# A change to a kernel

A Trainium2 kernel in Tile for eight cores. Each change is traced through the code before it is run; then its result is given, and at the end why.

## The inputs

From the reference program:

~~~python
D_MODEL = 1024
BATCH = 1
SEQ = 512
DEPTH = 1
HGRN_HEADS = 4
HGRN_HEAD_DIM = 128
HGRN_WIDTH = HGRN_HEADS * HGRN_HEAD_DIM
HGRN_CHUNK = 64
FOX_HEADS = 8
FOX_HEAD_DIM = 64
FOX_WIDTH = FOX_HEADS * FOX_HEAD_DIM
FOX_QBLOCK = 128
PEER_HEADS = 8
PEER_DK = 256
PEER_DK_HALF = PEER_DK // 2
N_KEYS = 128
N_EXPERTS = N_KEYS * N_KEYS
PEER_TOPK = 16
PEER_CHUNK = 128
RMS_EPS = 1e-6
_IN_SIZES = (HGRN_WIDTH, HGRN_WIDTH, HGRN_WIDTH, HGRN_WIDTH,
             FOX_WIDTH, FOX_WIDTH, FOX_WIDTH, FOX_HEADS,
             D_MODEL, D_MODEL)
IN_WIDTH = sum(_IN_SIZES)
IN_SPLITS = tuple(int(v) for v in np.cumsum(_IN_SIZES)[:-1])
kernel_name = "hgrn2_fox_gated_peer_block"
_drawn_inputs = setup_float32
def setup_float32(seed: int = 0) -> dict:
    key = jax.random.key(0)
    ks = jax.random.split(key, 16)
    f32 = jnp.float32
    nrm = lambda k, shape, s: jax.random.normal(k, shape, f32) * s
    return {
        "x": nrm(ks[0], (BATCH, SEQ, D_MODEL), 1.0),
        "norm_mix_w": 1.0 + nrm(ks[1], (DEPTH, D_MODEL), 0.02),
        "w_in": nrm(ks[2], (DEPTH, D_MODEL, IN_WIDTH), D_MODEL ** -0.5),
        "hgrn_lb_logits": nrm(ks[3], (DEPTH + 1, HGRN_WIDTH), 0.5),
        "hgrn_norm_w": 1.0 + nrm(ks[4], (DEPTH, HGRN_WIDTH), 0.02),
        "fox_f_bias": 2.0 + nrm(ks[5], (DEPTH, FOX_HEADS), 0.5),
        "w_branch_hgrn": nrm(ks[6], (DEPTH, HGRN_WIDTH, D_MODEL), HGRN_WIDTH ** -0.5),
        "w_branch_fox": nrm(ks[7], (DEPTH, FOX_WIDTH, D_MODEL), FOX_WIDTH ** -0.5),
        "w_out": nrm(ks[8], (DEPTH, D_MODEL, D_MODEL), D_MODEL ** -0.5),
        "norm_ffn_w": 1.0 + nrm(ks[9], (DEPTH, D_MODEL), 0.02),
        "peer_w_q": nrm(ks[10], (DEPTH, D_MODEL, PEER_HEADS * PEER_DK), D_MODEL ** -0.5),
        "peer_sub_keys": nrm(ks[11], (DEPTH, PEER_HEADS, 2, N_KEYS, PEER_DK_HALF), PEER_DK_HALF ** -0.5),
        "peer_u": nrm(ks[12], (DEPTH, N_EXPERTS, D_MODEL), D_MODEL ** -0.5),
        "peer_v": nrm(ks[13], (DEPTH, N_EXPERTS, D_MODEL), 0.5),
        "norm_final_w": 1.0 + nrm(ks[14], (D_MODEL,), 0.02),
    }
def setup_float32(seed=0):
    import zlib
    import numpy as np
    out = dict(_drawn_inputs(seed))
    spreads = {}
    factors = {'hgrn_norm_w': 3.012, 'norm_final_w': 2.874}
    for name, (base, spread) in spreads.items():
        noise = np.random.default_rng([zlib.crc32(name.encode()), seed]).standard_normal(out[name].shape)
        drawn = base * np.exp(spread * noise) if base else spread * noise
        out[name] = __import__('jax').numpy.asarray(drawn.astype(out[name].dtype))
    for name, factor in factors.items():
        out[name] = (out[name] * factor).astype(out[name].dtype)
    return out
def setup_inputs():
    return {k: jnp.asarray(v).astype(jnp.bfloat16) for k, v in setup_float32(0).items()}
~~~

## The kernel

This version passes the check below. Parts that the changes do not touch are left out, as marked.

~~~python
import concourse.bass as bass
from concourse import mybir
from concourse.kernels.custom_comms.mesh import (
    tile_mesh_allgather_device,
    tile_mesh_alltoall_device,
    tile_mesh_einops_device,
    tile_mesh_reducescatter_device,
)
BF = mybir.dt.bfloat16
F32 = mybir.dt.float32
U32 = mybir.dt.uint32
A = mybir.AluOpType
AF = mybir.ActivationFunctionType
AX = mybir.AxisListType
RG = [list(range(8))]
ALL = ("core_a", "core_b", "hbm")
NQ = 4
def input_shard_spec():
    return {
        "hgrn_lb_logits": (None, ("core_a", "core_b")),
        "hgrn_norm_w": (None, ALL),
        "fox_f_bias": (None, ALL),
        "peer_w_q": (None, None, ALL),
        "peer_sub_keys": (None, ALL, None, None, None),
        "peer_u": (None, ALL, None),
        "peer_v": (None, ALL, None),
    }
def kernel(tc, ins, outs):
    nc = tc.nc
    V, S, G, PE, SP = nc.vector, nc.scalar, nc.gpsimd, nc.tensor, nc.sync
    pid = SP.partition_id()
    x = ins["x"]
    def later(inst, before):
        tc.add_manual_dep(inst.ins, before.ins.name, mybir.DependencyInfo(mybir.DependencyClass.NoSync, mybir.DependencyReason.DATA))
        return inst
    def after_dep(inst, before):
        tc.add_manual_dep(inst.ins, before.ins.name, mybir.DependencyInfo(mybir.DependencyClass.Sync, mybir.DependencyReason.DATA))
# ... lines 38 to 41 left out
    ):
        def bank(dt=F32, tag="mx"):
            n = 512 if dt == F32 else 1024
            return ps.tile([128, n], dt, tag=tag, name=tag, bufs={"mx": 4, "ut": 2, "v": 2}[tag])
        ident = keep.tile([128, 128], BF, name="ident")
        G.memset(ident[:], 1.0)
        G.affine_select(ident[:], ident[:], pattern=[[-1, 128]], compare_op=A.is_equal, fill=0.0, base=0, channel_multiplier=1)
        epst = keep.tile([128, 1], F32, name="epst")
        V.memset(epst[:], 1e-6)
        mhalf = keep.tile([128, 4], F32, name="mhalf")
# ... lines 52 to 56 left out
        mp = peer_cm.__enter__()
        xt = [mp.tile([128, 1024], BF, name=f"x{i}", tag=f"x{i}") for i in range(4)]
        wn8 = mp.tile([8, 128], BF, name="wn8")
# ... lines 60 to 63 left out
        wst = mp.tile([128, 8, 712], BF, name="wst")
        wv = mp.tile([128, 8, 192], BF, name="wv")
        def wcols(off, n):
            return w_in[0, :, bass.ds(off, n)].rearrange("(k p) c -> p k c", p=128)
        head = (pid // 2) * 128
        par = (pid % 2) * 64
        SP.dma_start(out=wst[:, :, 200:328], in_=wcols(head + 512, 128))
        SP.dma_start(out=wst[:, :, 328:456], in_=wcols(head, 128))
        SP.dma_start(out=wst[:, :, 0:64], in_=wcols(pid * 64 + 2560, 64))
        SP.dma_start(out=wst[:, :, 64:65], in_=wcols(pid + 3584, 1))
        SP.dma_start(out=wst[:, :, 72:136], in_=wcols(pid * 64 + 2048, 64))
        SP.dma_start(out=wst[:, :, 136:200], in_=wcols(pid * 64 + 1536, 64))
        SP.dma_start(out=wv[:, :, 0:64], in_=wcols(head + 1088 - par, 64))
        SP.dma_start(out=wv[:, :, 64:128], in_=wcols(pid * 64 + 1024, 64))
        SP.dma_start(out=wv[:, :, 128:192], in_=wcols(pid * 64 + 3072, 64))
        SP.dma_start(out=wst[:, :, 456:584], in_=wcols(pid * 128 + 3592, 128))
        SP.dma_start(out=wst[:, :, 584:712], in_=wcols(pid * 128 + 4616, 128))
        lbt = mp.tile([128, 2], BF, name="lbt")
        S.dma_start(out=lbt[:], in_=ins["hgrn_lb_logits"].rearrange("a c -> c a"))
        nwt = mp.tile([128, 1], BF, name="nwt")
        S.dma_start(out=nwt[64:128, :], in_=ins["hgrn_norm_w"].rearrange("a c -> c a"))
        fbt = mp.tile([128, 1], BF, name="fbt")
        S.dma_start(out=fbt[64:65, :], in_=ins["fox_f_bias"][:, :])
        wq = keep.tile([128, 8, 256], BF, name="wq")
        SP.dma_start(out=wq[:], in_=ins["peer_w_q"][0].rearrange("(k p) n -> p k n", p=128))
        keys = keep.tile([128, 2, 128], BF, name="keys")
        SP.dma_start(out=keys[:], in_=ins["peer_sub_keys"][0, 0].rearrange("a n d -> n a d"))
        ut = keep.tile([128, 8, 2048], BF, name="ut")
        us = []
        def load_u(es, behind=None):
            for e in es:
                u = keep.tile([128, 1024], BF, tag="us", name="us", bufs=9)
                d = SP.dma_start(out=u[:], in_=ins["peer_u"][0, 128 * e:128 * e + 128, :])
                if behind is not None:
                    after_dep(d, behind)
                us.append(u)
        load_u(range(4))
        wab = mp.tile([128, 8, 1024], BF, name="wab")
        SP.dma_start(out=wab[0:64], in_=ins["w_branch_fox"][0].rearrange("(s p) n -> p s n", p=64))
        SP.dma_start(out=wab[64:128], in_=ins["w_branch_hgrn"][0].rearrange("(s p) n -> p s n", p=64))
        wout = mp.tile([128, 8, 1024], BF, name="wout")
        SP.dma_start(out=wout[:], in_=ins["w_out"][0].rearrange("(k p) n -> p k n", p=128))
        xown = mp.tile([128, 512], BF, name="xown")
        wfb = mp.tile([128, 512], BF, name="wfb")
        for hh in range(2):
            for q in range(NQ):
                SP.dma_start(out=xown[64 * hh + q:64 * hh + 64:4, :], in_=x[0, bass.ds(pid * 64 + 16 * q, 16), 512 * hh:512 * hh + 512])
            SP.dma_start(out=wfb[64 * hh:64 * hh + 64, :], in_=ins["norm_ffn_w"][0:1, 512 * hh:512 * hh + 512].partition_broadcast(64))
        load_u(range(4, 9))
        ones = mp.tile([128, 512], BF, name="ones")
        V.memset(ones[:], 1.0)
        pwarm = bank(F32, "v")
        def keep_warm(n):
            for _ in range(n):
                PE.matmul(pwarm[:], lhsT=ones[:, 0:128], rhs=ones[:], start=True, stop=True)
        keep_warm(7)
        xT = mp.tile([128, 8, 512], BF, name="xT")
        ssq = mp.tile([128, 4], F32, name="ssq")
        rst = mp.tile([128, 4], F32, name="rst")
        junk = mp.tile([128, 1024], BF, name="junk")
        identf = mp.tile([128, 128], F32, name="identf")
        fmask = mp.tile([128, 128], BF, name="fmask")
        V.memset(fmask[:], 0.0)
        hmask = mp.tile([128, 128], F32, name="hmask")
        V.memset(hmask[:], 0.0)
        for j in range(4):
            V.memset(hmask[32 * j:32 * j + 32, 32 * j:32 * j + 32], 1.0)
        V.tensor_copy(identf[:], ident[:])
        ident2 = mp.tile([128, 128], BF, name="ident2")
        V.tensor_scalar(ident2[:], ident[:], 2.0, None, op0=A.mult)
        onef = mp.tile([128, 128], F32, name="onef")
        V.memset(onef[:], 1.0)
        pwn = bank(BF, "ut")
        PE.transpose(pwn[:, 0:8], wn8[:], ident[0:8, 0:8])
        wcol = mp.tile([128, 8], BF, name="wcol")
        V.tensor_copy(wcol[:], pwn[:, 0:8])
        pts = []
        for i in range(4):
            S.activation(junk[:], xt[i][:], AF.Square, accum_out=ssq[:, i:i + 1])
            pt = bank(BF)
            for k in range(8):
                PE.transpose(pt[:, 128 * k:128 * k + 128], xt[i][:, 128 * k:128 * k + 128], ident[:])
            keep_warm(1)
            V.tensor_tensor(xT[:, :, 128 * i:128 * i + 128], pt[:].rearrange("p (k t) -> p k t", k=8), wcol[:].unsqueeze(2).to_broadcast([128, 8, 128]), op=A.mult)
        pair = mp.tile([128, 128], F32, name="pair")
        G.tensor_copy(pair[:, 0:64], identf[:, 0:64])
        G.tensor_copy(pair[:, 64:128], identf[:, 64:128])
        G.tensor_copy(pair[64:128, 0:64], identf[64:128, 64:128])
        G.tensor_copy(pair[0:64, 64:128], identf[0:64, 0:64])
        for j in range(4):
            r = slice(32 * j, 32 * j + 32)
            G.affine_select(hmask[r, r], hmask[r, r], pattern=[[1, 32]], compare_op=A.is_ge, fill=0.0, base=0, channel_multiplier=-1)
        G.affine_select(fmask[:], fmask[:], pattern=[[-1, 128]], compare_op=A.is_ge, fill=1e30, base=0, channel_multiplier=1)
        stb = mp.tile([128, 4, 128], BF, name="stb")
        def proj(lo, n, parts=1, tag="mx", behind=None):
            p = bank(F32, tag)
            w = 512 // parts
            for c in range(0, 512, w):
                for k in range(8):
                    mm = PE.matmul(p[0:n, c:c + w], lhsT=wst[:, k, lo:lo + n], rhs=xT[:, k, c:c + w], start=(k == 0), stop=(k == 7))
                    if behind is not None and c + k == 0:
                        later(mm, behind)
            return p
        pf = proj(200, 128, parts=2)
        pq = bank()
        for k in range(4):
            PE.matmul(pq[:], lhsT=wst[:, k, 328:456], rhs=xT[:, k, :], start=(k == 0), stop=False)
        prb = bank(F32, "ut")
        dg = mp.tile([128, 4, 128], F32, name="dg", tag="thf")
        V.tensor_scalar(rst[:], ssq[:], 1.0 / 1024, 1e-6, op0=A.mult, op1=A.add)
        G.tensor_tensor(rst[:], rst[:], mhalf[:], op=A.pow)
        for i in range(4):
            V.tensor_scalar(dg[:, i, :], identf[:], rst[:, i:i + 1], None, op0=A.mult)
            PE.matmul(prb[:, 128 * i:128 * i + 128], lhsT=onef[:], rhs=dg[:, i, :], start=True, stop=True)
        rbc = mp.tile([128, 512], F32, name="rbc")
        S.copy(rbc[:], prb[:])
        for k in range(4, 8):
            PE.matmul(pq[:], lhsT=wst[:, k, 328:456], rhs=xT[:, k, :], start=False, stop=(k == 7))
        lb = mp.tile([128, 4], F32, name="lb")
        V.tensor_tensor(lb[:, 0:1], lbt[:, 0:1], lbt[:, 1:2], op=A.subtract)
        S.activation(lb[:, 1:2], lb[:, 0:1], AF.Tanh, scale=0.5)
        V.tensor_scalar(lb[:, 2:3], lb[:, 1:2], 0.25, 0.75, op0=A.mult, op1=A.add)
        V.tensor_scalar(lb[:, 3:4], lb[:, 1:2], -0.25, 0.25, op0=A.mult, op1=A.add)
        lbA, lbB = lb[:, 2:3], lb[:, 3:4]
        nfb = mp.tile([128, 1], F32, name="nfb")
        V.tensor_scalar(nfb[64:65, :], fbt[64:65, :], -1.0, None, op0=A.mult)
        nlbB = mp.tile([128, 1], F32, name="nlbB")
        V.tensor_scalar(nlbB[:], lbB, -1.0, None, op0=A.mult)
        man.__exit__(None, None, None)
        def perm(ap):
            return ap.rearrange("p (s q t) -> p s q t", s=8, q=4)
        def rs(out, p, lo=0, hi=128, **kw):
            return V.tensor_tensor(out, p[lo:hi, :], rbc[lo:hi, :], op=A.mult)
        thf = mp.tile([128, 512], F32, name="thf", tag="thf")
        rs(thf[:], pf)
        S.activation(thf[:], thf[:], AF.Tanh, scale=0.5)
        sqz = mp.tile([128, 512], F32, name="sqz", tag="sc", bufs=2)
        rs(sqz[:], pq)
        sq = mp.tile([128, 512], BF, name="sq")
        last_silu = S.activation(sq[:], sqz[:], AF.Silu)
        kk = mp.tile([128, 512], BF, name="kk")
        G.tensor_scalar(kk[:], thf[:], nlbB[:], lbB, op0=A.mult, op1=A.add)
        exp_set = later(S.preload_act_table_set("natural_log_exp_and_others"), last_silu)
        lf = mp.tile([128, 512], F32, name="lf", tag="x0")
        i0 = S.activation(lf[:], thf[:], AF.Ln, bias=lbA, scale=lbB)
        later(i0, exp_set)
        L = mp.tile([128, 16, 32], F32, name="L", tag="x1")
        Lscan = V.tensor_tensor_scan(L[:].rearrange("p c t -> p (c t)"), ones[:], lf[:], 0.0, op0=A.mult, op1=A.add)
        Lr = mp.tile([128, 16, 32], F32, name="Lr", tag="x2")
        V.tensor_tensor(Lr[:], L[:], L[:, :, 15:16].to_broadcast([128, 16, 32]), op=A.subtract)
        Lr2 = Lr[:].rearrange("p c t -> p (c t)")
        eq = mp.tile([128, 512], BF, name="eq")
        S.activation(eq[:], Lr2, AF.Exp)
        ek = mp.tile([128, 512], BF, name="ek")
        S.activation(ek[:], Lr2, AF.Exp, scale=-1.0)
        qd = mp.tile([128, 512], BF, name="qd")
        V.tensor_tensor(qd[:], sq[:], eq[:], op=A.mult)
        kd = mp.tile([128, 512], BF, name="kd")
        V.tensor_tensor(kd[:], kk[:], ek[:], op=A.mult)
        Fc = mp.tile([128, 15], F32, name="Fc")
        V.tensor_tensor(Fc[:].unsqueeze(2), L[:, 1:16, 15:16], L[:, 0:15, 15:16], op=A.subtract)
        S.activation(Fc[:], Fc[:], AF.Exp)
        qs = mp.tile([128, 15, 32], BF, name="qs")
        G.tensor_tensor(qs[:], qd[:, 32:512].rearrange("p (c t) -> p c t", c=15), Fc[:].unsqueeze(2).to_broadcast([128, 15, 32]), op=A.mult)
        pk = proj(0, 65)
        zf = mp.tile([128, 2, 512], F32, name="zf")
        z = zf[64:65]
        rs(z[:, 0, :], pk, 64, 65)
        S.activation(z[:, 1, :], z[:, 0, :], AF.Abs, bias=fbt[64:65, :])
        S.activation(z[:, 0, :], z[:, 0, :], AF.Relu, bias=nfb[64:65, :], scale=-1.0)
        fk = mp.tile([64, 512], BF, name="fk")
        rs(fk[:], pk, 0, 64)
        pqg = proj(72, 128)
        fq = mp.tile([64, 512], BF, name="fq")
        later(V.scalar_tensor_tensor(fq[:], pqg[0:64, :], -0.125, rbc[0:64, :], op0=A.mult, op1=A.mult), Lscan)
        gz = mp.tile([128, 512], F32, name="gz")
        V.tensor_tensor(gz[64:128].rearrange("p (s t q) -> p s q t", s=8, q=4), perm(pqg[64:128, :]), perm(rbc[64:128, :]), op=A.mult)
        i1 = S.activation(z[:, 1, :], z[:, 1, :], AF.Exp, scale=-1.0)
        later(i1, exp_set)
        S.activation(z[:, 1, :], z[:, 1, :], AF.Ln, bias=1.0)
        V.tensor_tensor(z[:, 0, :], z[:, 0, :], z[:, 1, :], op=A.add)
        V.tensor_tensor_scan(z[:, 1, :], ones[64:65, :], z[:, 0, :], 0.0, op0=A.mult, op1=A.subtract)
        va = mp.tile([128, 4, 192], BF, name="va")
        vh, vf = va[:, :, 0:128], va[:, :, 128:192]
        for i2 in range(2):
            pv = bank()
            for i in (2 * i2, 2 * i2 + 1):
                o = 192 * (i % 2)
                for k in range(8):
                    PE.matmul(pv[:, o:o + 192], lhsT=xT[:, k, 128 * i:128 * i + 128], rhs=wv[:, k, :], start=(k == 0), stop=(k == 7))
            for i in (2 * i2, 2 * i2 + 1):
                o = 192 * (i % 2)
                S.mul(va[:, i, :], pv[:, o:o + 192], rst[:, i:i + 1])
        ptk = bank(BF)
        for i in range(4):
            PE.transpose(ptk[:, 128 * i:128 * i + 128], kd[:, 128 * i:128 * i + 128], ident[:])
        kdn = mp.tile([128, 512], BF, name="kdn")
        V.tensor_copy(kdn[:], ptk[:, 0:512])
        psc = bank(F32, "ut")
        for i in range(4):
            PE.matmul(psc[:, 128 * i:128 * i + 128], lhsT=kd[:, 128 * i:128 * i + 128], rhs=qd[:, 128 * i:128 * i + 128], start=True, stop=True)
        Q = [None] * 16
        R = [None] * 16
        pkv = [bank() for _ in range(4)]
        for i in range(4):
            for j in range(4):
                r = slice(32 * j, 32 * j + 32)
                kv_end = PE.matmul(pkv[j][:, 128 * i:128 * i + 128], lhsT=kdn[r, 128 * i:128 * i + 128], rhs=vh[r, i, :], start=True, stop=True)
        for i in range(4):
            for j in range(4):
# ... lines 274 to 276 left out
                Q[c] = mp.tile([128, 128], F32, tag="Q", name="Q", bufs=4) if c < 14 else mp.tile([128, 128], BF, name="Q14")
                if c == 0:
                    Q0 = V.tensor_copy(Q[c][:], pkv[0][:, 0:128])
                else:
                    V.scalar_tensor_tensor(Q[c][:], Q[c - 1][:], Fc[:, c - 1:c], pkv[j][:, 128 * i:128 * i + 128], op0=A.mult, op1=A.add)
                R[c] = Q[c]
                if c < 14:
                    R[c] = mp.tile([128, 128], BF, tag="R", name="R", bufs=14)
                    (S.copy if c % 2 else G.tensor_copy)(R[c][:], Q[c][:])
        osq = mp.tile([128, 512], BF, name="osq")
        orr = mp.tile([128, 512], F32, name="orr", tag="thf")
        orp = mp.tile([128, 512], F32, name="orp", tag="x0")
        sg = mp.tile([128, 512], F32, name="sg", tag="x2")
        G.tensor_scalar(sg[64:128, :], gz[64:128, :], -80.0, None, op0=A.max)
        S.activation(sg[64:128, :], sg[64:128, :], AF.Exp, scale=-1.0)
        S.activation(sg[64:128, :], sg[64:128, :], AF.Ln, bias=1.0)
        S.activation(sg[64:128, :], sg[64:128, :], AF.Exp, scale=-1.0)
        G.tensor_tensor(sg[64:128, :], gz[64:128, :], sg[64:128, :], op=A.mult)
        ab = mp.tile([128, 8, 64], BF, name="ab")
        ab4 = ab[:].rearrange("p s (t q) -> p s q t", q=4)
        ot = mp.tile([128, 512], F32, name="ot", tag="x1")
        pcb = bank(F32, "v")
        PE.matmul(pcb[:], lhsT=onef[64:65, :], rhs=z[:, 1, :], start=True, stop=True)
        cb = mp.tile([128, 512], F32, name="cb", tag="x3")
        S.copy(cb[:], pcb[:])
        mxs = mp.tile([128, 16], F32, name="mxs")
        PT = mp.tile([128, 4, 4, 128], BF, name="PT")
        scs = [None] * 4
        def fox_scores(i):
            n = 128 * (i + 1)
            pS = bank(F32, "v")
            PE.matmul(pS[:, 0:n], lhsT=fq[:, 128 * i:n], rhs=fk[:, 0:n], start=True, stop=False)
            PE.matmul(pS[:, n - 128:n], lhsT=ident[:], rhs=fmask[:], start=False, stop=True)
            sc = mp.tile([128, 512], F32, tag="sc", name="sc", bufs=2)
            V.tensor_tensor_reduce(sc[:, 0:n], pS[:, 0:n], cb[:, 0:n], 1.0, 3e38, op0=A.add, op1=A.min, accum_out=mxs[:, i:i + 1])
            scs[i] = sc
        def fox_probs(i):
            n = 128 * (i + 1)
            P = mp.tile([128, 512], BF, tag="P", name="P", bufs=4)
            e = S.activation(P[:, 0:n], scs[i][:, 0:n], AF.Exp, scale=-1.0, bias=mxs[:, i:i + 1], accum_out=mxs[:, 4 + i:5 + i])
            dr = mp.tile([128, 128], BF, tag="dr", name="dr", bufs=2)
            V.reciprocal(mxs[:, 8 + i:9 + i], mxs[:, 4 + i:5 + i])
            V.tensor_scalar(dr[:], ident[:], mxs[:, 8 + i:9 + i], None, op0=A.mult)
            ptp = bank(F32, "ut")
            for j in range(i + 1):
                PE.matmul(ptp[:, 128 * j:128 * j + 128], lhsT=P[:, 128 * j:128 * j + 128], rhs=dr[:], start=True, stop=True)
            (V.tensor_copy if i == 3 else S.copy)(PT[:, 0:i + 1, i, :], ptp[:, 0:n].rearrange("p (j t) -> p j t", t=128))
            return e
        gab = mp.tile([128, 8, 2, 64], BF, name="gab")
        def gate(g):
            pg = proj(456 + 128 * g, 128, tag="ut")
            gc = mp.tile([128, 512], F32, name="gc", tag="gc", bufs=2)
            S.copy(gc[:], pg[:])
            return G.tensor_tensor(gab[:, :, g, :].rearrange("p s (t q) -> p s q t", q=4), perm(gc[:]), perm(rbc[:]), op=A.mult)
# ... lines 331 to 338 left out
        for hh in range(2):
# ... lines 340 to 359 left out
        gr = mp.tile([128, 8, 2, 64], BF, name="gr")
# ... lines 361 to 366 left out
        wqT = keep.tile([128, 2, 1024], BF, name="wqT")
        keyT = keep.tile([128, 2, 128], BF, name="keyT")
        wsc = keep.tile([128, 8, 256], BF, name="wsc")
        def u_tiles(es, on, behind=None, evict_behind=None):
            for e, eng in zip(es, on):
                pu = bank(BF, ("ut", "v")[e % 2])
                for k in range(8):
                    tr = PE.transpose(pu[:, 128 * k:128 * k + 128], us[e][:, 128 * k:128 * k + 128], ident[:])
                    if k == 0 and behind is not None:
                        later(tr, behind)
                pu3 = pu[:].rearrange("p (k n) -> p k n", k=8)
                ev = (V.tensor_copy if eng == "v" else S.copy)(ut[:, :, 128 * e:128 * e + 128], pu3)
                if eng == "s":
                    later(ev, gr_done)
                if evict_behind is not None and evict_behind.ins.engine == ev.ins.engine:
                    later(ev, evict_behind)
        def key_tiles(behind):
            pkT = bank(BF, "ut")
            for p in range(2):
                tr = PE.transpose(pkT[:, 128 * p:128 * p + 128], keys[:, p, :], ident[:])
                if p == 0:
                    later(tr, behind)
            V.tensor_copy(keyT[:].rearrange("p a n -> p (a n)"), pkT[:, 0:256])
            for p in range(2):
                pt = bank(BF, "ut")
                for k in range(8):
                    PE.transpose(pt[:, 128 * k:128 * k + 128], wq[:, k, 128 * p:128 * p + 128], ident[:])
                V.tensor_copy(wqT[:, p, :], pt[:])
        def score_weights(behind, evict_behind):
            for k2 in range(4):
                pw = bank(F32, "ut")
                for kk2 in range(2):
                    k = 2 * k2 + kk2
                    for p in range(2):
                        mm = PE.matmul(pw[:, 256 * kk2 + 128 * p:256 * kk2 + 128 * p + 128], lhsT=wqT[:, p, 128 * k:128 * k + 128], rhs=keyT[:, p, :], start=True, stop=True)
                        if k2 + kk2 + p == 0:
                            later(mm, behind)
                later(S.copy(wsc[:, 2 * k2:2 * k2 + 2, :].rearrange("p k n -> p (k n)"), pw[:]), evict_behind)
        rab = mp.tile([128, 8, 64], BF, name="rab")
        tile_mesh_alltoall_device(tc, rab[:], ab[:], replica_groups=RG)
        gelu_set = later(later(S.preload_act_table_set("gelu_and_others"), ab_done), last_norm)
        gr_done = later(S.activation(gr[:], gr[:], AF.Tanh, scale=0.5), gelu_set)
        u_tiles(range(0, 4), "vvvs", fox_end, ab_last)
        key_tiles(fox_end)
        ph = bank(F32, "v")
        PE.matmul(ph[:], lhsT=ident2[:], rhs=xown[:], start=True, stop=False)
        m1 = mp.tile([128, 8, 64], BF, name="m1")
        m2 = mp.tile([128, 8, 64], BF, name="m2")
        mg = mg0 = None
        for hh in range(2):
            pa, pb = bank(), bank()
            for k in range(4 * hh, 4 * hh + 4):
                o = 64 * (k % 4)
                for s in range(8):
                    PE.matmul(pa[:, o:o + 64], lhsT=wab[64:128, s, 128 * k:128 * k + 128], rhs=rab[64:128, s, :], start=(s == 0), stop=(s == 7))
                    mg0 = mg if k == 0 and s == 1 else mg0
                    mg = PE.matmul(pb[:, o:o + 64], lhsT=wab[0:64, s, 128 * k:128 * k + 128], rhs=rab[0:64, s, :], start=(s == 0), stop=(s == 7))
            ks = slice(4 * hh, 4 * hh + 4)
            V.scalar_tensor_tensor(m1[:, ks, :], gr[:, ks, 0, :], 1.0, pa[:, 0:256].rearrange("p (k t) -> p k t", k=4), op0=A.add, op1=A.mult)
            V.scalar_tensor_tensor(m2[:, ks, :], gr[:, ks, 1, :], 1.0, pb[:, 0:256].rearrange("p (k t) -> p k t", k=4), op0=A.add, op1=A.mult)
            V.tensor_tensor(m1[:, ks, :], m1[:, ks, :], m2[:, ks, :], op=A.add)
        load_u(range(9, 16), mg0)
        h2 = keep.tile([128, 512], F32, name="h2")
        for k in range(8):
            for hh in range(2):
                wo = PE.matmul(ph[64 * hh:64 * hh + 64, :], lhsT=m1[:, k, :], rhs=wout[:, k, 512 * hh:512 * hh + 512], start=False, stop=(k == 7))
        st2 = keep.tile([128, 4], F32, name="st2")
        h2sq = S.activation(junk[:, 0:512], ph[:], AF.Square, scale=0.5, accum_out=st2[:, 0:1])
        u_tiles(range(4, 6), "vs", wo, h2sq)
        pst = bank()
        st_mm = PE.matmul(pst[:, 0:1], lhsT=pair[:], rhs=st2[:, 0:1], start=True, stop=True)
        score_weights(st_mm, h2sq)
        u_tiles(range(6, 8), "vs", st_mm)
        V.tensor_scalar(st2[:, 1:2], pst[:, 0:1], 4.0 / 1024, 4e-6, op0=A.mult, op1=A.add)
        G.tensor_tensor(st2[:, 1:2], st2[:, 1:2], mhalf[:, 0:1], op=A.pow)
        h2d = nc.dram_tensor("h2d", [NQ, 16, 1024], F32)
        h2c = [keep.tile([128, 128], F32, name=f"h2c{q}") for q in range(NQ)]
        xn2 = mp.tile([128, 512], BF, name="xn2")
        V.scalar_tensor_tensor(xn2[:], ph[:], st2[:, 1:2], wfb[:], op0=A.mult, op1=A.mult)
        V.tensor_scalar(h2[:], ph[:], 0.5, None, op0=A.mult)
# ... lines 447 to 449 left out
        x2s = mp.tile([128, 8, 64], BF, name="x2s")
        V.tensor_copy(x2s[:].rearrange("p (h k) t -> p k h t", h=2), pt2[:, 0:512].rearrange("p (k h t) -> p k h t", k=4, h=2))
        x2 = keep.tile([128, 8, 512], BF, name="x2")
        tile_mesh_allgather_device(tc, x2[:].rearrange("p k (r t) -> p k r t", r=8), x2s[:], "R p k t -> S p k R t", replica_groups=RG)
        u_tiles(range(8, 16), "vsvvsvvs", xtr)
        peer_cm.__exit__(None, None, None)
        with tc.sbuf_pool(name="peer", bufs=1, reuse_waits="tile") as pp:
            iot = pp.tile([128, 128, 16], BF, name="iot")
            G.iota(iot[:], pattern=[[1, 128], [0, 16]], base=0, channel_multiplier=0, allow_small_or_imprecise_dtypes=True)
            iob = pp.tile([128, 16], F32, name="iob")
            G.iota(iob[:], pattern=[[1, 16]], base=0, channel_multiplier=0, allow_small_or_imprecise_dtypes=True)
            s0a = pp.tile([128, NQ, 256], F32, name="s0a")
            for q in range(NQ):
                pss2 = bank()
                for k in range(8):
                    mm = PE.matmul(pss2[:, 0:256], lhsT=x2[:, k, q::4], rhs=wsc[:, k, :], start=(k == 0), stop=(k == 7))
                    first_mm = mm if q + k == 0 else first_mm
                S.copy(s0a[:, q, :], pss2[:, 0:256])
            vt = pp.tile([128, 16, 1024], BF, name="vt")
            for q in range(NQ):
                for hh in range(2):
                    d = SP.dma_start(out=h2d[q][:, 512 * hh:512 * hh + 512], in_=h2[64 * hh + q:64 * hh + 64:4, :])
                    after_dep(d, first_mm)
            for q in range(NQ):
                S.dma_start(out=h2c[q][:], in_=h2d[q].rearrange("t (b n) -> (t b) n", b=8))
            cidx = [None] * NQ
            def topk(q):
                s0 = s0a[:, q].rearrange("p (a n) -> p a n", a=2)
                s1 = pp.tile([128, 2, 128], F32, tag="s1", name="s1", bufs=1)
                vv = pp.tile([128, 2, 16], F32, tag="vv", name="vv", bufs=2)
                ix = pp.tile([128, 2, 16], U32, tag="ix", name="ix", bufs=2)
                two = range(2)
                for p in two:
                    V.max(vv[:, p, 0:8], s0[:, p, :])
                for p in two:
                    V.match_replace(s1[:, p, :], vv[:, p, 0:8], s0[:, p, :], -3e38)
                for p in two:
                    V.max(vv[:, p, 8:16], s1[:, p, :])
                for p in two:
                    V.max_index(ix[:, p, 0:8], vv[:, p, 0:8], s0[:, p, :])
                ca = pp.tile([128, 16, 16], F32, tag="ca", name="ca", bufs=1)
                V.tensor_tensor(ca[:], vv[:, 0, :].unsqueeze(2).to_broadcast([128, 16, 16]), vv[:, 1:2, :].to_broadcast([128, 16, 16]), op=A.add)
                for p in two:
                    V.max_index(ix[:, p, 8:16], vv[:, p, 8:16], s1[:, p, :])
                ixf = pp.tile([128, 2, 16], BF, tag="ixf", name="ixf", bufs=2)
                ca2 = ca[:].rearrange("p a b -> p (a b)")
                cb2 = pp.tile([128, 256], F32, tag="cb2", name="cb2", bufs=1)
                tv = pp.tile([128, 16], F32, tag="tv", name="tv", bufs=2)
                ti = pp.tile([128, 16], U32, tag="ti", name="ti", bufs=2)
                gt = pp.tile([128, 3, 16], F32, tag="gt", name="gt", bufs=2)
                gs = pp.tile([128, 2], F32, tag="gs", name="gs", bufs=2)
                V.max(tv[:, 0:8], ca2)
                V.tensor_copy(ixf[:], ix[:])
                V.match_replace(cb2[:], tv[:, 0:8], ca2, -3e38)
                V.max_index(ti[:, 0:8], tv[:, 0:8], ca2)
                V.max(tv[:, 8:16], cb2[:])
                jk = pp.tile([128, 2, 16], U32, tag="jk", name="jk", bufs=2)
                V.max_index(ti[:, 8:16], tv[:, 8:16], cb2[:])
                V.tensor_scalar(gt[:, 0, :], tv[:], tv[:, 0:1], None, op0=A.subtract)
                S.activation(gt[:, 0, :], gt[:, 0, :], AF.Tanh, scale=0.5)
                V.tensor_scalar(jk[:, 0, :], ti[:], 4, None, op0=A.logical_shift_right)
                V.tensor_scalar(jk[:, 1, :], ti[:], 15, None, op0=A.bitwise_and)
                eqt = pp.tile([128, 2, 16, 16], BF, tag="eqt", name="eqt", bufs=1)
                co = pp.tile([128, 3, 16], BF, tag="co", name="co", bufs=2)
                V.tensor_tensor(eqt[:], jk[:].unsqueeze(3).to_broadcast([128, 2, 16, 16]), iob[:].unsqueeze(1).unsqueeze(1).to_broadcast([128, 2, 16, 16]), op=A.is_equal)
                V.tensor_scalar(gt[:, 1, :], gt[:, 0, :], -1.0, 1.0, op0=A.mult, op1=A.add)
                V.tensor_tensor(eqt[:], eqt[:], ixf[:].unsqueeze(2).to_broadcast([128, 2, 16, 16]), op=A.mult)
                V.reciprocal(gt[:, 1, :], gt[:, 1, :])
                with nc.allow_low_precision(reason="exact small integers, one nonzero term each"):
                    V.tensor_reduce(co[:, 0:2, :], eqt[:], axis=AX.X, op=A.add)
                V.scalar_tensor_tensor(gt[:, 2, :], gt[:, 0, :], 1.0, gt[:, 1, :], op0=A.add, op1=A.mult)
                V.tensor_reduce(gs[:, 0:1], gt[:, 2, :], axis=AX.X, op=A.add)
                V.reciprocal(gs[:, 1:2], gs[:, 0:1])
                V.tensor_scalar(co[:, 2, :], gt[:, 2, :], gs[:, 1:2], None, op0=A.mult)
                rc = pp.tile([16, 8, 48], BF, tag="rc", name="rc", bufs=2)
                tile_mesh_einops_device(tc, rc[:], co[:].rearrange("p a b -> p (a b)"), rearrange="R (S i) c -> S i R c", replica_groups=RG, stream="idx")
                cidx[q] = rc
            grt = [None] * NQ
            hot = [None] * NQ
            def gates_a(q):
                rc = cidx[q]
                rt = pp.tile([16, 3, 128], BF, tag="rt", name="rt", bufs=2)
                V.tensor_copy(rt[:].rearrange("p v (r k) -> p r v k", r=8), rc[:].rearrange("p r (v k) -> p r v k", v=3))
                pti = bank(BF, "ut")
                for v in range(3):
                    PE.transpose(pti[:, 16 * v:16 * v + 16], rt[:, v, :], ident[0:16, 0:16])
                it = pp.tile([128, 3, 16], BF, tag="it", name="it", bufs=2)
                V.tensor_copy(it[:].rearrange("p v i -> p (v i)"), pti[:, 0:48])
                oq = pp.tile([128, 128, 16], BF, tag="oq", name="oq", bufs=2)
                op_ = pp.tile([128, 128, 16], BF, tag="op", name="op", bufs=2)
                V.tensor_tensor(oq[:], iot[:], it[:, 1:2, :].to_broadcast([128, 128, 16]), op=A.is_equal)
                V.tensor_tensor(op_[:], iot[:], it[:, 0:1, :].to_broadcast([128, 128, 16]), op=A.is_equal)
                V.tensor_tensor(op_[:], op_[:], it[:, 2:3, :].to_broadcast([128, 128, 16]), op=A.mult)
                hot[q] = (oq, op_)
            def gates_b(q):
                oq, op_ = hot[q]
                gsd = pp.tile([128, 8, 16, 16], BF, tag="gsd", name="gsd", bufs=2)
                for t4 in range(4):
                    pg = bank(F32, "ut")
                    for t in range(4):
                        i = 4 * t4 + t
                        PE.matmul(pg[:, 128 * t:128 * t + 128], lhsT=oq[:, :, i], rhs=op_[:, :, i], start=True, stop=True)
                    S.copy(gsd[:, :, :, 4 * t4:4 * t4 + 4].rearrange("p s a t -> p (s a) t"), pg[:].rearrange("p (t e) -> p e t", t=4))
                gq = pp.tile([128, 8, 256], BF, tag="gq", name="gq", bufs=NQ)
                tile_mesh_alltoall_device(tc, gq[:], gsd[:].rearrange("p s a t -> p s (a t)"), replica_groups=RG, stream="g")
                grt[q] = gq
            at = pp.tile([128, 16, 4, 128], BF, name="at", tag="at")
            last_mm = [None]
            def upart(es):
                for e in es:
                    pu = bank()
                    for k in range(8):
                        mm = PE.matmul(pu[:], lhsT=ut[:, k, 128 * e:128 * e + 128], rhs=x2[:, k, :], start=(k == 0), stop=(k == 7))
                    if e < 8:
                        d = SP.dma_start(out=vt[:, 2 * e:2 * e + 2, :], in_=ins["peer_v"][0, 256 * e:256 * e + 256, :].rearrange("(a p) d -> p a d", p=128))
                        after_dep(d, first_mm if e == 0 else last_mm[0])
                    last_mm[0] = mm
                    S.activation(at[:, e].rearrange("p q m -> p m q"), pu[:].rearrange("p (m q) -> p m q", q=4), AF.Gelu)
            wts = [None] * NQ
            def weigh(q, hh):
                if hh == 0:
                    wts[q] = pp.tile([128, 16, 8, 16], BF, tag="wt", name="wt", bufs=2)
                es = slice(8 * hh, 8 * hh + 8)
                V.tensor_tensor(wts[q][:, es], at[:, es, q, :].rearrange("p a (r t) -> p a r t", r=8), grt[q][:].rearrange("p r (a t) -> p a r t", a=16)[:, es], op=A.mult)
            def vhalf(q, ys, hh, mid=None, at_e=8):
                wt = wts[q]
                py = bank(F32, "v")
                for e in range(16):
                    if e == at_e and mid is not None:
                        mid()
                    PE.matmul(py[:], lhsT=wt[:, e].rearrange("p r t -> p (r t)"), rhs=vt[:, e, 512 * hh:512 * hh + 512], start=(e == 0), stop=(e == 15))
                (S.copy if hh == 0 else V.tensor_copy)(ys[:, 512 * hh:512 * hh + 512], py[:])
            def vsend(q, ys):
                yr = pp.tile([128, 128], BF, tag="yr", name="yr", bufs=2)
                tile_mesh_reducescatter_device(tc, yr[:], ys[:], "R (S t) (b n) -> S (t b) n", {"b": 8}, replica_groups=RG)
                return yr
            def finish(q, yr):
                V.tensor_tensor(h2c[q][:], h2c[q][:], yr[:], op=A.add)
                jk2 = pp.tile([128, 128], BF, tag="jk2", name="jk2", bufs=2)
                st3 = pp.tile([128, 3], F32, tag="st3", name="st3", bufs=2)
                S.activation(jk2[:], h2c[q][:], AF.Square, accum_out=st3[:, 0:1])
                prs = bank()
                PE.matmul(prs[:, 0:1], lhsT=blk[:].rearrange("p g j -> p (g j)"), rhs=st3[:, 0:1], start=True, stop=True)
                V.tensor_scalar(st3[:, 1:2], prs[:, 0:1], 1.0 / 1024, 1e-6, op0=A.mult, op1=A.add)
                G.tensor_tensor(st3[:, 2:3], st3[:, 1:2], mhalf[:, 0:1], op=A.pow)
                yo = pp.tile([128, 128], BF, tag="yo", name="yo", bufs=2)
                V.scalar_tensor_tensor(yo[:], h2c[q][:], st3[:, 2:3], wlb[:], op0=A.mult, op1=A.mult)
                ya = ut[0:16, 4 * (q % 2):4 * (q % 2) + 4, :].rearrange("p k n -> p (k n)").rearrange("p (r d) -> p r d", r=8)
                tile_mesh_allgather_device(tc, ya, yo[:], "R (t b) n -> S t R (b n)", {"b": 8}, replica_groups=RG, stream="ag")
                SP.dma_start(out=outs[0][0].rearrange("(r q t) d -> q t r d", r=8, q=4)[q], in_=ya)
            blk = pp.tile([128, 16, 8], F32, name="blk")
            G.memset(blk[:], 1.0)
            G.affine_select(blk[:], blk[:], pattern=[[-8, 16], [0, 8]], compare_op=A.is_ge, fill=0.0, base=0, channel_multiplier=1)
            G.affine_select(blk[:], blk[:], pattern=[[8, 16], [0, 8]], compare_op=A.is_ge, fill=0.0, base=7, channel_multiplier=-1)
            man = tc.manual_schedule(engines={V.engine})
            man.__enter__()
            yst = [pp.tile([128, 1024], BF, tag="ys", name="ys", bufs=2) for _ in range(2)] * 2
# ... lines 607 to 617 left out
            gates_b(1)
            weigh(0, 0)
            topk(3)
            wlb = pp.tile([128, 128], BF, name="wlb")
            for t in range(16):
                d = SP.dma_start(out=wlb[8 * t:8 * t + 8, :], in_=ins["norm_final_w"].rearrange("(b n) -> b n", b=8))
                after_dep(d, last_mm[0])
            upart(range(13, 16))
            weigh(0, 1)
            gates_a(2)
            vhalf(0, yst[0], 0)
            weigh(1, 0)
            weigh(1, 1)
            gates_b(2)
            gates_a(3)
            vhalf(0, yst[0], 1)
            y0 = vsend(0, yst[0])
            gates_b(3)
            vhalf(1, yst[1], 0)
            weigh(2, 0)
            weigh(2, 1)
            vhalf(1, yst[1], 1)
            y1 = vsend(1, yst[1])
# ... lines 641 to 643 left out
            vhalf(2, yst[2], 0, mid=lambda: finish(0, y0))
            weigh(3, 0)
            weigh(3, 1)
            vhalf(2, yst[2], 1, mid=lambda: finish(1, y1))
            y2 = vsend(2, yst[2])
# ... lines 649 to 654 left out
~~~

## The check

Each version is built for the chip and then run in the instruction-level simulator with its race detector on. The run must end, and the outputs must be finite and agree with the reference within bounds. A version can fail by a data race, a semaphore race, a deadlock, NaN or inf, wrong values, a read of memory that it has not written, or a refusal by the build. The simulator fills memory that was never written with NaN and refuses most reads of bytes that still belong to an earlier tile. Tile gives a tile its slot at its first write; tiles of one tag take their slots in the order in which the code first writes them, while other ready work may be reordered; a deadlock over slots is found when the kernel is built.

## Change 1, to the kernel above

~~~diff
--- before.py
+++ after.py
@@ -139,6 +139,9 @@
         V.tensor_copy(wcol[:], pwn[:, 0:8])
         pts = []
         for i in range(4):
+            if i == 3:
+                V.tensor_scalar(rst[:], ssq[:], 1.0 / 1024, 1e-6, op0=A.mult, op1=A.add)
+                G.tensor_tensor(rst[:], rst[:], mhalf[:], op=A.pow)
             S.activation(junk[:], xt[i][:], AF.Square, accum_out=ssq[:, i:i + 1])
             pt = bank(BF)
             for k in range(8):
@@ -165,20 +168,12 @@
                         later(mm, behind)
             return p
         pf = proj(200, 128, parts=2)
-        pq = bank()
-        for k in range(4):
-            PE.matmul(pq[:], lhsT=wst[:, k, 328:456], rhs=xT[:, k, :], start=(k == 0), stop=False)
         prb = bank(F32, "ut")
-        dg = mp.tile([128, 4, 128], F32, name="dg", tag="thf")
-        V.tensor_scalar(rst[:], ssq[:], 1.0 / 1024, 1e-6, op0=A.mult, op1=A.add)
-        G.tensor_tensor(rst[:], rst[:], mhalf[:], op=A.pow)
         for i in range(4):
-            V.tensor_scalar(dg[:, i, :], identf[:], rst[:, i:i + 1], None, op0=A.mult)
-            PE.matmul(prb[:, 128 * i:128 * i + 128], lhsT=onef[:], rhs=dg[:, i, :], start=True, stop=True)
+            PE.matmul(prb[:, 128 * i:128 * i + 128], lhsT=rst[:, i:i + 1].to_broadcast([128, 128]), rhs=identf[:], start=True, stop=True)
         rbc = mp.tile([128, 512], F32, name="rbc")
         S.copy(rbc[:], prb[:])
-        for k in range(4, 8):
-            PE.matmul(pq[:], lhsT=wst[:, k, 328:456], rhs=xT[:, k, :], start=False, stop=(k == 7))
+        pq = proj(328, 128)
         lb = mp.tile([128, 4], F32, name="lb")
         V.tensor_tensor(lb[:, 0:1], lbt[:, 0:1], lbt[:, 1:2], op=A.subtract)
         S.activation(lb[:, 1:2], lb[:, 0:1], AF.Tanh, scale=0.5)
@@ -196,14 +191,10 @@
             return V.tensor_tensor(out, p[lo:hi, :], rbc[lo:hi, :], op=A.mult)
         thf = mp.tile([128, 512], F32, name="thf", tag="thf")
         rs(thf[:], pf)
-        S.activation(thf[:], thf[:], AF.Tanh, scale=0.5)
-        sqz = mp.tile([128, 512], F32, name="sqz", tag="sc", bufs=2)
-        rs(sqz[:], pq)
-        sq = mp.tile([128, 512], BF, name="sq")
-        last_silu = S.activation(sq[:], sqz[:], AF.Silu)
+        last_tanh = S.activation(thf[:], thf[:], AF.Tanh, scale=0.5)
         kk = mp.tile([128, 512], BF, name="kk")
         G.tensor_scalar(kk[:], thf[:], nlbB[:], lbB, op0=A.mult, op1=A.add)
-        exp_set = later(S.preload_act_table_set("natural_log_exp_and_others"), last_silu)
+        exp_set = later(S.preload_act_table_set("natural_log_exp_and_others"), last_tanh)
         lf = mp.tile([128, 512], F32, name="lf", tag="x0")
         i0 = S.activation(lf[:], thf[:], AF.Ln, bias=lbA, scale=lbB)
         later(i0, exp_set)
@@ -212,14 +203,20 @@
         Lr = mp.tile([128, 16, 32], F32, name="Lr", tag="x2")
         V.tensor_tensor(Lr[:], L[:], L[:, :, 15:16].to_broadcast([128, 16, 32]), op=A.subtract)
         Lr2 = Lr[:].rearrange("p c t -> p (c t)")
-        eq = mp.tile([128, 512], BF, name="eq")
-        S.activation(eq[:], Lr2, AF.Exp)
         ek = mp.tile([128, 512], BF, name="ek")
         S.activation(ek[:], Lr2, AF.Exp, scale=-1.0)
-        qd = mp.tile([128, 512], BF, name="qd")
-        V.tensor_tensor(qd[:], sq[:], eq[:], op=A.mult)
         kd = mp.tile([128, 512], BF, name="kd")
         V.tensor_tensor(kd[:], kk[:], ek[:], op=A.mult)
+        zq = mp.tile([128, 512], F32, name="zq", tag="sc", bufs=2)
+        rs(zq[:], pq)
+        eq = mp.tile([128, 512], F32, name="eq")
+        V.tensor_scalar(eq[:], zq[:], -80.0, None, op0=A.max)
+        later(S.activation(eq[:], eq[:], AF.Exp, scale=-1.0), exp_set)
+        S.activation(eq[:], eq[:], AF.Ln, bias=1.0)
+        V.tensor_tensor(eq[:], Lr2, eq[:], op=A.subtract)
+        S.activation(eq[:], eq[:], AF.Exp)
+        qd = mp.tile([128, 512], BF, name="qd")
+        V.tensor_tensor(qd[:], zq[:], eq[:], op=A.mult)
         Fc = mp.tile([128, 15], F32, name="Fc")
         V.tensor_tensor(Fc[:].unsqueeze(2), L[:, 1:16, 15:16], L[:, 0:15, 15:16], op=A.subtract)
         S.activation(Fc[:], Fc[:], AF.Exp)
@@ -233,16 +230,6 @@
         S.activation(z[:, 0, :], z[:, 0, :], AF.Relu, bias=nfb[64:65, :], scale=-1.0)
         fk = mp.tile([64, 512], BF, name="fk")
         rs(fk[:], pk, 0, 64)
-        pqg = proj(72, 128)
-        fq = mp.tile([64, 512], BF, name="fq")
-        later(V.scalar_tensor_tensor(fq[:], pqg[0:64, :], -0.125, rbc[0:64, :], op0=A.mult, op1=A.mult), Lscan)
-        gz = mp.tile([128, 512], F32, name="gz")
-        V.tensor_tensor(gz[64:128].rearrange("p (s t q) -> p s q t", s=8, q=4), perm(pqg[64:128, :]), perm(rbc[64:128, :]), op=A.mult)
-        i1 = S.activation(z[:, 1, :], z[:, 1, :], AF.Exp, scale=-1.0)
-        later(i1, exp_set)
-        S.activation(z[:, 1, :], z[:, 1, :], AF.Ln, bias=1.0)
-        V.tensor_tensor(z[:, 0, :], z[:, 0, :], z[:, 1, :], op=A.add)
-        V.tensor_tensor_scan(z[:, 1, :], ones[64:65, :], z[:, 0, :], 0.0, op0=A.mult, op1=A.subtract)
         va = mp.tile([128, 4, 192], BF, name="va")
         vh, vf = va[:, :, 0:128], va[:, :, 128:192]
         for i2 in range(2):
@@ -254,6 +241,16 @@
             for i in (2 * i2, 2 * i2 + 1):
                 o = 192 * (i % 2)
                 S.mul(va[:, i, :], pv[:, o:o + 192], rst[:, i:i + 1])
+        pqg = proj(72, 128)
+        fq = mp.tile([64, 512], BF, name="fq")
+        later(V.scalar_tensor_tensor(fq[:], pqg[0:64, :], -0.125, rbc[0:64, :], op0=A.mult, op1=A.mult), Lscan)
+        gz = mp.tile([128, 512], F32, name="gz")
+        V.tensor_tensor(gz[64:128].rearrange("p (s t q) -> p s q t", s=8, q=4), perm(pqg[64:128, :]), perm(rbc[64:128, :]), op=A.mult)
+        i1 = S.activation(z[:, 1, :], z[:, 1, :], AF.Exp, scale=-1.0)
+        later(i1, exp_set)
+        S.activation(z[:, 1, :], z[:, 1, :], AF.Ln, bias=1.0)
+        V.tensor_tensor(z[:, 0, :], z[:, 0, :], z[:, 1, :], op=A.add)
+        V.tensor_tensor_scan(z[:, 1, :], ones[64:65, :], z[:, 0, :], 0.0, op0=A.mult, op1=A.subtract)
         ptk = bank(BF)
         for i in range(4):
             PE.transpose(ptk[:, 128 * i:128 * i + 128], kd[:, 128 * i:128 * i + 128], ident[:])
@@ -407,7 +404,6 @@
         gelu_set = later(later(S.preload_act_table_set("gelu_and_others"), ab_done), last_norm)
         gr_done = later(S.activation(gr[:], gr[:], AF.Tanh, scale=0.5), gelu_set)
         u_tiles(range(0, 4), "vvvs", fox_end, ab_last)
-        key_tiles(fox_end)
         ph = bank(F32, "v")
         PE.matmul(ph[:], lhsT=ident2[:], rhs=xown[:], start=True, stop=False)
         m1 = mp.tile([128, 8, 64], BF, name="m1")
@@ -435,12 +431,13 @@
         u_tiles(range(4, 6), "vs", wo, h2sq)
         pst = bank()
         st_mm = PE.matmul(pst[:, 0:1], lhsT=pair[:], rhs=st2[:, 0:1], start=True, stop=True)
+        key_tiles(wo)
         score_weights(st_mm, h2sq)
         u_tiles(range(6, 8), "vs", st_mm)
         V.tensor_scalar(st2[:, 1:2], pst[:, 0:1], 4.0 / 1024, 4e-6, op0=A.mult, op1=A.add)
         G.tensor_tensor(st2[:, 1:2], st2[:, 1:2], mhalf[:, 0:1], op=A.pow)
         h2d = nc.dram_tensor("h2d", [NQ, 16, 1024], F32)
-        h2c = [keep.tile([128, 128], F32, name=f"h2c{q}") for q in range(NQ)]
+        h2c = [keep.tile([64, 256], F32, name=f"h2c{q}") for q in range(NQ)]
         xn2 = mp.tile([128, 512], BF, name="xn2")
         V.scalar_tensor_tensor(xn2[:], ph[:], st2[:, 1:2], wfb[:], op0=A.mult, op1=A.mult)
         V.tensor_scalar(h2[:], ph[:], 0.5, None, op0=A.mult)
@@ -471,7 +468,7 @@
                     d = SP.dma_start(out=h2d[q][:, 512 * hh:512 * hh + 512], in_=h2[64 * hh + q:64 * hh + 64:4, :])
                     after_dep(d, first_mm)
             for q in range(NQ):
-                S.dma_start(out=h2c[q][:], in_=h2d[q].rearrange("t (b n) -> (t b) n", b=8))
+                S.dma_start(out=h2c[q][:], in_=h2d[q].rearrange("t (b n) -> (t b) n", b=4))
             cidx = [None] * NQ
             def topk(q):
                 s0 = s0a[:, q].rearrange("p (a n) -> p a n", a=2)
@@ -578,29 +575,33 @@
                     if e == at_e and mid is not None:
                         mid()
                     PE.matmul(py[:], lhsT=wt[:, e].rearrange("p r t -> p (r t)"), rhs=vt[:, e, 512 * hh:512 * hh + 512], start=(e == 0), stop=(e == 15))
-                (S.copy if hh == 0 else V.tensor_copy)(ys[:, 512 * hh:512 * hh + 512], py[:])
+                if q < 3 or hh == 0:
+                    S.copy(ys[:, 512 * hh:512 * hh + 512], py[:])
+                else:
+                    S.copy(ys[:, 512:704], py[:, 0:192])
+                    V.tensor_copy(ys[:, 704:1024], py[:, 192:512])
             def vsend(q, ys):
-                yr = pp.tile([128, 128], BF, tag="yr", name="yr", bufs=2)
-                tile_mesh_reducescatter_device(tc, yr[:], ys[:], "R (S t) (b n) -> S (t b) n", {"b": 8}, replica_groups=RG)
+                yr = pp.tile([64, 256], BF, tag="yr", name="yr", bufs=2)
+                tile_mesh_reducescatter_device(tc, yr[:], ys[:], "R (S t) (b n) -> S (t b) n", {"b": 4}, replica_groups=RG)
                 return yr
             def finish(q, yr):
                 V.tensor_tensor(h2c[q][:], h2c[q][:], yr[:], op=A.add)
-                jk2 = pp.tile([128, 128], BF, tag="jk2", name="jk2", bufs=2)
-                st3 = pp.tile([128, 3], F32, tag="st3", name="st3", bufs=2)
+                jk2 = pp.tile([64, 256], BF, tag="jk2", name="jk2", bufs=2)
+                st3 = pp.tile([64, 3], F32, tag="st3", name="st3", bufs=2)
                 S.activation(jk2[:], h2c[q][:], AF.Square, accum_out=st3[:, 0:1])
                 prs = bank()
-                PE.matmul(prs[:, 0:1], lhsT=blk[:].rearrange("p g j -> p (g j)"), rhs=st3[:, 0:1], start=True, stop=True)
-                V.tensor_scalar(st3[:, 1:2], prs[:, 0:1], 1.0 / 1024, 1e-6, op0=A.mult, op1=A.add)
-                G.tensor_tensor(st3[:, 2:3], st3[:, 1:2], mhalf[:, 0:1], op=A.pow)
-                yo = pp.tile([128, 128], BF, tag="yo", name="yo", bufs=2)
+                PE.matmul(prs[0:64, 0:1], lhsT=blk[:].rearrange("p g j -> p (g j)"), rhs=st3[:, 0:1], start=True, stop=True)
+                V.tensor_scalar(st3[:, 1:2], prs[0:64, 0:1], 1.0 / 1024, 1e-6, op0=A.mult, op1=A.add)
+                G.tensor_tensor(st3[:, 2:3], st3[:, 1:2], mhalf[0:64, 0:1], op=A.pow)
+                yo = pp.tile([64, 256], BF, tag="yo", name="yo", bufs=2)
                 V.scalar_tensor_tensor(yo[:], h2c[q][:], st3[:, 2:3], wlb[:], op0=A.mult, op1=A.mult)
                 ya = ut[0:16, 4 * (q % 2):4 * (q % 2) + 4, :].rearrange("p k n -> p (k n)").rearrange("p (r d) -> p r d", r=8)
-                tile_mesh_allgather_device(tc, ya, yo[:], "R (t b) n -> S t R (b n)", {"b": 8}, replica_groups=RG, stream="ag")
+                tile_mesh_allgather_device(tc, ya, yo[:], "R (t b) n -> S t R (b n)", {"b": 4}, replica_groups=RG, stream="ag")
                 SP.dma_start(out=outs[0][0].rearrange("(r q t) d -> q t r d", r=8, q=4)[q], in_=ya)
-            blk = pp.tile([128, 16, 8], F32, name="blk")
+            blk = pp.tile([64, 16, 4], F32, name="blk")
             G.memset(blk[:], 1.0)
-            G.affine_select(blk[:], blk[:], pattern=[[-8, 16], [0, 8]], compare_op=A.is_ge, fill=0.0, base=0, channel_multiplier=1)
-            G.affine_select(blk[:], blk[:], pattern=[[8, 16], [0, 8]], compare_op=A.is_ge, fill=0.0, base=7, channel_multiplier=-1)
+            G.affine_select(blk[:], blk[:], pattern=[[-4, 16], [0, 4]], compare_op=A.is_ge, fill=0.0, base=0, channel_multiplier=1)
+            G.affine_select(blk[:], blk[:], pattern=[[4, 16], [0, 4]], compare_op=A.is_ge, fill=0.0, base=3, channel_multiplier=-1)
             man = tc.manual_schedule(engines={V.engine})
             man.__enter__()
             yst = [pp.tile([128, 1024], BF, tag="ys", name="ys", bufs=2) for _ in range(2)] * 2
@@ -618,16 +619,16 @@
             gates_b(1)
             weigh(0, 0)
             topk(3)
-            wlb = pp.tile([128, 128], BF, name="wlb")
+            wlb = pp.tile([64, 256], BF, name="wlb")
             for t in range(16):
-                d = SP.dma_start(out=wlb[8 * t:8 * t + 8, :], in_=ins["norm_final_w"].rearrange("(b n) -> b n", b=8))
+                d = SP.dma_start(out=wlb[4 * t:4 * t + 4, :], in_=ins["norm_final_w"].rearrange("(b n) -> b n", b=4))
                 after_dep(d, last_mm[0])
             upart(range(13, 16))
             weigh(0, 1)
+            weigh(1, 0)
+            weigh(1, 1)
             gates_a(2)
             vhalf(0, yst[0], 0)
-            weigh(1, 0)
-            weigh(1, 1)
             gates_b(2)
             gates_a(3)
             vhalf(0, yst[0], 1)
~~~

### Trace

1. The diff, hunk by hunk.
   - Hunk 1 moves the `rst` pair (V.tensor_scalar on `ssq`, G pow) into the loop, under `if i == 3`.
   - Hunk 2 drops `dg`, feeds `rst` broadcast as lhsT against `identf`, and replaces the split `pq` with `proj(328, 128)` (tag "mx").
   - Hunk 3 drops `sq`/`sqz` and the Silu. `exp_set` now follows `last_tanh`.
   - Hunk 4 makes `eq` F32 and computes silu through exp/ln. `zq` takes tag "sc".
   - Hunks 5 and 6 move the `pqg` block after the `va` loop.
   - Hunks 7 and 8 move `key_tiles` after `st_mm` with `wo` as predecessor, and make `h2c` [64, 256].
   - Hunk 9 uses b=4 in the `h2c` load.
   - Hunk 10 splits the `ys` copy by engine and reshapes `yr`, `jk2`, `st3`, `yo` and `blk` to 64 rows.
   - Hunk 11 makes `wlb` [64, 256] and moves `weigh(1, *)` before `gates_a(2)`.

2. Hunk 1, by loop trips. `ssq = mp.tile([128, 4], F32, name="ssq")` is a fresh tile. Its only printed writer is `S.activation(junk[:], xt[i][:], AF.Square, accum_out=ssq[:, i:i + 1])`.
   - Trip 0 writes column 0, trip 1 column 1, trip 2 column 2. The condition is false on each.
   - Trip 3 first emits `V.tensor_scalar(rst[:], ssq[:], 1.0 / 1024, 1e-6, ...)`, which reads all four columns. Only afterwards does it emit the activation that writes `ssq[:, 3:4]`.
   
   Could dependency tracking put the activation first? The read is traced before the write, so the edge is a write-after-read: the column-3 activation must wait for the tensor_scalar. That is the opposite of what the value needs, and reordering of ready work cannot undo it.

3. Does anything else fill column 3 earlier? The lines between the tile call and the loop are printed: memsets of `fmask`, `hmask` and `onef`, writes of `identf` and `ident2`, and the `wcol` work. None names `ssq`. The omitted ranges before it precede the tile's creation, so they cannot write under that name. The tile has its own name, hence its own tag, and column 3 has no writer before the read. The 4 bytes per partition at offset 12 of `ssq` are therefore read unwritten, on all 128 partitions, on every schedule and every core.

4. What follows from that read? The simulator fills such bytes with NaN, so `rst[:, 3]` would be NaN after the multiply-add and the pow. It would then enter `prb[:, 384:512]` by the matmul with `i = 3`, and `S.mul(va[:, 3, :], ..., rst[:, 3:4])`. No later line recomputes `rst`, because hunk 2 deletes the old pair. The fault is thus first a read of never-written memory; NaN is its consequence.

5. Hunk 2's matmul: `lhsT=rst[:, i:i + 1].to_broadcast([128, 128])` gives out[m, n] = sum over k of rst[k, i] * identf[k, n] = rst[n, i], which is the wanted broadcast. Both operands are F32 in SBUF. Partition comes from dim 0 and the zero step is along the free dimension. Each group writes 128 disjoint columns and does not accumulate across groups, so clearing has_written for the bank is harmless. `pq = proj(328, 128)` accumulates k = 0..7 in one bank, as the split form did. The algebra closes.

6. Hunks 3 and 4: is the silu right? `eq` becomes max(z, -80), then exp(-z), at most about 5.5e34, finite in F32. Ln with bias 1 gives ln(1 + e^-z). `Lr2 - eq` followed by Exp gives exp(Lr) * sigmoid(z), and `qd = zq * eq` is silu(z) * exp(Lr). `zq` is written by `rs(zq[:], pq)` before its reads. The exp-and-ln set named in `exp_set` covers both functions, as the Trainium skill's ScalarE page says of that named set. No name `sq` remains in the printed code. In place on `eq`, each write follows the read of the same instruction. This closes for valid `rbc`.

7. Hunks 5 and 6: `pqg` is written by `proj(72, 128)` before `fq` and `gz`. `z[:, 1, :]` had its Abs earlier, and its Exp still precedes the `pcb` matmul that reads it. `fk` and `va` do not need `pqg`. Closed.

8. Hunk 7: `score_weights` reads `keyT` and `wqT`; `key_tiles(wo)` is called on the line just before it. `wo` is the last `w_out` matmul and precedes `st_mm` in the text, so the NoSync edge runs forward on TensorE. The "ut" banks used by `key_tiles` are drained by V.tensor_copy of their own transposes. No earlier reader of `keyT` is printed. Closed.

9. Hunks 8 to 10, shapes. 16 tokens times 4 blocks is 64 rows of 256, matching `h2c`, `yr`, `yo` and the b=4 strings. `blk` keeps p with 4g <= p <= 4g + 3, so its [64, 64] view sums each token's four rows. `prs[0:64, 0:1]` has M = 64 and K = 64, and `mhalf[0:64, 0:1]` matches `st3`. The `ys` copies for q = 3, hh = 1 cover 512:704 and 704:1024 without gap or overlap. If they ran at once in the one `py` bank, two engines would meet there; the language orders same-bank accesses of two engines within a tensor, so this closes.

10. Hunk 11: `weigh(1, 0)` reads `grt[1]`, set by the printed `gates_b(1)` above it, and `at`, whose last printed part is `upart(range(13, 16))`, also above. Under the manual VectorE order it now waits for the exchange of `gates_b(1)`. That exchange's inputs come from earlier PE and ScalarE work and from `hot[1]`, not from `gates_a(2)`. Tag "wt" has 2 slots for q = 0 and 1. No cycle appears in the printed lines. `wlb` rows 4t..4t+3 for t = 0..15 fill all 64 partitions.

11. Weighing: steps 5 to 10 leave nothing broken. Steps 2 and 3 give a certain fault, early in the run and independent of schedule: column 3 of `ssq` is read by the moved tensor_scalar before the only instruction that writes it. Nothing in the build's known rules stops it sooner. The forecast is a failure by a read of unwritten memory; a report of the resulting NaN is the close alternative.

Verdict before the run: it reads memory that it has not written, or goes out of bounds (chance of passing: 3 in 100).

### Result

The version read memory that it had not written, or went out of bounds.

~~~text
concourse.bass_interp.WorkerFailure: Worker process crashed during simulation: 1 (exit code 1), 2 (exit code 1), 3 (exit code 1), 4 (exit code 1), 5 (exit code 1), 6 (exit code 1), 7 (exit code 1), 8 (exit code 1)
Worker 1 raised RuntimeError: Attempt to read data for sbuf tensor ssq_195 (id: 37) accessed memory that's partially uninitialized
(The other workers' errors are in this exception's `raised`, and on stderr.)
~~~

## Trying a fix

Steps 2 and 3 found this fault: the message names `ssq_195` in SBUF as partially uninitialized, which is their unwritten column 3, and all 8 workers crashed. A repair must put the `rst` pair after trip 3's Square activation.

~~~diff
--- before.py
+++ after.py
@@ -140,8 +140,8 @@
         pts = []
         for i in range(4):
+            S.activation(junk[:], xt[i][:], AF.Square, accum_out=ssq[:, i:i + 1])
             if i == 3:
                 V.tensor_scalar(rst[:], ssq[:], 1.0 / 1024, 1e-6, op0=A.mult, op1=A.add)
                 G.tensor_tensor(rst[:], rst[:], mhalf[:], op=A.pow)
-            S.activation(junk[:], xt[i][:], AF.Square, accum_out=ssq[:, i:i + 1])
             pt = bank(BF)
             for k in range(8):
~~~

All four columns of `ssq` now have writers before the `tensor_scalar`, so `rst` is whole before the broadcast matmuls and `S.mul` read it. The patch adds no tile, bank or wait back from VectorE to ScalarE, so slots and order stay sound. The risk is a fault later in the run that this early stop hid: the silu through exp and ln, the 64-row collectives, or a left-out line. The traced shapes and values close, so a pass is likely. Chance of passing: 88 in 100.

The patched version passed the check.

The pass confirms that the moved pair was the only fault the check could find; the patched version was not run on a chip. The patch cures the fault: `rst` is now formed from four written sums. It keeps the pair inside the loop and every other line of change 1, and gives up only a read that could never have been right. Staying inside the loop keeps the placement that change 1 wanted and is not needed for correctness: the pair after the loop, as before the change, would also read four written columns. No hunk was tested alone, and no other printed place shows the same slip.

## Why change 1 failed

Tile takes dependencies from the traced accesses in program order, so a write traced after a read waits for that read, and no schedule can put it first. The check's refusal of unwritten memory does the rest. Before the change, the pair stood after the whole loop, which protected it. A chip would be harmed too (not run): column 3 would hold stale bytes, and `rst[:, 3:4]` scales `va` and forms `rbc` for the last 128 tokens.

The trace in hindsight. Steps 2 and 3 decided the case and hold. Step 10 is loose on `at`: `weigh(1, 0)` reads `at[:, 0:8]`, whose writers are left out, and of these two calls only `weigh(1, 1)` reads `at[:, 8:16]`, which `upart(range(13, 16))` completes. Step 10 also rested on a left-out call for `hot[1]`. The pass of the patched version settles its cycle question and bears out the results of steps 5 to 9, taken together and for the simulator only.

To carry over. When a reader of a whole tile is moved into the loop that fills it column by column, check that it stands after the last trip's write, not merely inside the last trip.
